# A change to a kernel

A Trainium2 kernel in raw Bass. Each change is traced through the code before it is run; then its result is given, and at the end why.

## The inputs

From the reference program:

~~~python
D_MODEL = 1024
BATCH = 1
SEQ = 256
DEPTH = 2
HEAD_DIM = 64
MOBA_HEADS = 8
MOBA_BLOCK = 256
MOBA_TOPK = 3
SB_HEADS = 8
MLA_HEADS = 8
MLA_Q_LORA = 256
MLA_KV_LORA = 128
MLA_NOPE = 64
MLA_ROPE = 32
MLA_V = 64
MLA_QK = MLA_NOPE + MLA_ROPE
ROPE_THETA = 500000.0
PARTIAL_ROT = HEAD_DIM // 4
Q_BLOCK = 128
D_FF = 2816
N_BRANCH = 3
BRANCH_W = 512
N_SUB = 3
EPS = 1e-6
MOBA_W = MOBA_HEADS * HEAD_DIM
SB_W = SB_HEADS * HEAD_DIM
SPLIT_1 = 3 * MOBA_W
SPLIT_2 = SPLIT_1 + 3 * SB_W
SPLIT_3 = SPLIT_2 + MLA_Q_LORA
SPLIT_4 = SPLIT_3 + MLA_KV_LORA
SPLIT_5 = SPLIT_4 + MLA_ROPE
N_IN = SPLIT_5 + N_BRANCH * D_MODEL
ROPE_THETA_2 = 10000.0
NORM_EPS = 1e-6
BIG = 1e9
NSA_HEADS = 8
NSA_KV_GROUPS = 2
NSA_HEADS_PER_GROUP = NSA_HEADS // NSA_KV_GROUPS
CMP_BLOCK = 32
CMP_STRIDE = 16
CMP_HIDDEN = 256
SLC_BLOCK = 64
SLC_TOPK = 16
WINDOW = 512
NSA_WIDTH = NSA_HEADS * HEAD_DIM
NSA_KV_WIDTH = NSA_KV_GROUPS * HEAD_DIM
DIFF_HEADS = 4
DIFF_QK_WIDTH = DIFF_HEADS * 2 * HEAD_DIM
def setup_inputs(seed=0):
    out = dict(first_inputs(seed))
    for name, value in second_inputs(seed + 1).items():
        if name != "x":
            out[name + "_2"] = value
    return out
def setup_inputs(seed=0):
    import zlib
    import numpy as np
    out = dict(_drawn_inputs(seed))
    spreads = {}
    factors = {'mla_q_norm': 4.281,
     'cmp_pos_k_2': 25.289,
     'cmp_k_w2_2': 2.675,
     'cmp_pos_v_2': 5.178,
     'diff_lq1_2': 4.712,
     'diff_lk1_2': 8.0,
     'diff_lq2_2': 3.483,
     'diff_lk2_2': 8.0,
     'diff_subln_2': 4.208,
     'sgu_norm_2': 8.0,
     'b_merge_2': 8.0,
     'sgu_b_2': 3.443,
     'ffn_norm_2': 2.92}
    for name, (base, spread) in spreads.items():
        noise = np.random.default_rng([zlib.crc32(name.encode()), seed]).standard_normal(out[name].shape)
        drawn = base * np.exp(spread * noise) if base else spread * noise
        out[name] = __import__('jax').numpy.asarray(drawn.astype(out[name].dtype))
    for name, factor in factors.items():
        out[name] = (out[name] * factor).astype(out[name].dtype)
    return out
~~~

## The kernel

This version passes the check below. Parts that the changes do not touch are left out, as marked.

~~~python
import math
from collections import Counter
from contextlib import ExitStack, contextmanager
import numpy as np
import concourse.bass as bass
from concourse import mybir
F32 = mybir.dt.float32
F32R = mybir.dt.float32r
I32 = mybir.dt.int32
ALU = mybir.AluOpType
ACT = mybir.ActivationFunctionType
AX = mybir.AxisListType
P = 128
S = 256
D = 1024
KD = D // P
DEPTH = 2
# ... lines 18 to 21 left out
TW = 2048
RING = 3
# ... lines 24 to 35 left out
ADA_PER_SUB = 24
ADA_UNITS = DEPTH * 3 * ADA_PER_SUB
# ... lines 38 to 66 left out
LAYER1 = {
# ... lines 68 to 107 left out
class Tally:
    def __init__(self, eng, sems):
        self.eng, self.sems, self.n, self.loops = eng, sems, Counter(), []
# ... lines 111 to 116 left out
    def counts(self, name):
        self.n[name] += 1
        return self.sems[name], UNIT.get(name, 1)
    def next(self, name, k=1):
        self.n[name] += k
        return self.sems[name], self.value(name, self.n[name])
    def nth(self, name, n):
        assert n >= 1, (name, n)
        return self.sems[name], self.value(name, n)
    @contextmanager
    def loop(self, count, per):
        before = Counter(self.n)
        with self.eng.Fori(0, count) as turn:
            self.loops.append((turn, per))
            yield turn
            self.loops.pop()
        for name in set(self.n) | set(per):
            made = self.n[name] - before[name]
            assert made in (0, per.get(name, 0)), (name, made)
            if made or not self.loops:
                self.n[name] = before[name] + per.get(name, 0) * count
def build(nc, w, ada, xin, cin, posin, const_in, block1_in, par1_in, block2_in, norms2_in, final_in, out):
    ctx = ExitStack()
    with ctx:
        def sb(name, shape, dt=F32):
            return ctx.enter_context(nc.sbuf_tensor(name, [P] + list(shape), dt))
        raw = sb("raw", [RING, TW])
        whi = sb("whi", [RING, TW], F32R)
# ... lines 145 to 152 left out
        ff = sb("ff", [4, S])
        adat = sb("adat", [2, D])
        cact = sb("cact", [D])
        merged = sb("merged", [KD, S])
        set_a = sb("set_a", [20, S])
        set_b = sb("set_b", [12, S])
        bufA = sb("bufA", [2, 384])
        bufB = sb("bufB", [2, 384])
# ... lines 161 to 163 left out
        tables2 = sb("tables2", [2, S])
        const = sb("const", [N_CONST])
        blk = sb("blk", [max(N_BLOCK1, N_BLOCK2)])
        par1_all = sb("par1_all", [DEPTH * N_PAR1])
        par1 = sb("par1", [N_PAR1])
        norms2_all = sb("norms2_all", [DEPTH * 16])
# ... lines 170 to 175 left out
        modc = sb("modc", [3, 24])
# ... lines 177 to 189 left out
        ps = ctx.enter_context(nc.psum_tensor("ps", [P, 8, 512], F32))
        def c(name, rows=P):
            a, b = CONSTS[name]
            return const[0:rows, a:b]
# ... lines 194 to 205 left out
        g_row = set_b[:, 4:8, :].rearrange("p c s -> p (c s)")
        h32 = merged
        H_BANK = (6, 7, 0, 1)
        final_row = adat[:, 0, :]
        ident = c("ident")
        stat = ps[:, 6, :].rearrange("p (c s) -> p c s", c=2)
        names = ["raw_full0", "raw_full1", "raw_full2", "hi_ready", "lo_ready", "tile_used",
                 "ada_full0", "ada_full1", "ada_used", "c_ready", "block1_over", "gt_ready", "first_used",
# ... lines 214 to 222 left out
                 "ct_ready", "ct_out", "rstd_ready", "vsum_ready", "ug_ready", "vr_ready", "oh_ready", "ol_ready",
                 "vs_ready", "sg_ready", "gh_pre", "gh_ready", "gl_ready", "lam_pre", "lam_exp",
                 "ang_ready", "tab_ready", "mix_done", "part_ready",
                 "xb32_ready", "hx_ready", "vq_ready", "odt_ready", "wt_ready"]
# ... lines 227 to 233 stand in the diff
        s_blk1 = ctx.enter_context(nc.semaphore("s_blk1"))
        s_blk2 = ctx.enter_context(nc.semaphore("s_blk2"))
        s_fnorm = ctx.enter_context(nc.semaphore("s_fnorm"))
        s_final = ctx.enter_context(nc.semaphore("s_final"))
        s_out = ctx.enter_context(nc.semaphore("s_out"))
        block = ctx.enter_context(nc.Block())
# ... lines 240 to 244 left out
        vb = set_b[:, 8:12, :].rearrange("p (t c) s -> p t (c s)", t=2)
        vm = set_a[:, 16:20, :].rearrange("p (t c) s -> p t (c s)", t=2)
        def q_sb(h, lo, hi):
            return set_b[64 * (h % 2):64 * (h % 2) + 64, h // 2, lo:hi]
        def k_sb(h, lo, hi):
            return set_b[64 * (h % 2):64 * (h % 2) + 64, 4 + h // 2, lo:hi]
# ... lines 251 to 254 left out
        pos_in = bufC[:, 0, 0:S].bitcast(I32)
        cq_raw = set_a[:, 12:15, :]
        kr = merged[64:96, 7, :]
        gs = ff[:, :, :]
        a32 = ff[:, 2:4, :]
        gate_sum = set_b[:, 0:2, :]
        up_sum = set_b[:, 2:4, :]
# ... lines 262 to 270 left out
        pcT = merged[0:N_CMP, :, :].rearrange("p a (b t) -> p (a b) t", b=2)
# ... lines 272 to 274 left out
        u_act = set_a[:, 0:4, :]
        vg = set_a[:, 4:8, :].rearrange("p (t c) s -> p t (c s)", t=2)
        hid = bufC[0:32, 0, 0:256]
# ... lines 278 to 288 stand in the diff
                self.turns, self.values, self.pair_units = turns, values, pair_units
                self.rows, self.double_turn, self.fused = rows, double_turn, fused
        def head_values(v, h, kb):
# ... lines 292 to 298 left out
                       lambda u: (64 * (u // 2 % 2), 64 * (u // 2 % 2) + 64), True)
        diff = Instance(q_sb, k_sb, 8, HD ** -0.5, 4, lambda u, kb: vb[:, kb, 128 * u:128 * u + 128], 1,
                        lambda u: (0, 128), False, fused=True)
# ... lines 302 to 314 stand in the diff
                    sp.wait_ge(sems["lo_ready"], turn * RING + j + 1)
                    sp.dma_start(raw[:, j, :], w[bass.ds(turn * RING + (RING + j), 1), :, :]
                                 .rearrange("a p n -> p (a n)")).then_inc(sems[f"raw_full{j}"], 16)
            for i in range(4):
                t, at = i // 2, slice(i % 2 * 512, i % 2 * 512 + 512)
                sp.wait_ge(s_final, i + 1)
                sp.dma_start(out[:, t, at], res[:, t, at]).then_inc(s_out, 16)
            sp.wait_ge(s_out, 64)
        @block.tensor
        def _(pe):
            T = Tally(pe, sems)
# ... lines 326 to 328 left out
            def blocks(out_ap, pairs, start=True, stop=True, skip=False):
                last = None
                for i, (sh, sl, mh, ml) in enumerate(pairs):
# ... lines 332 to 336 left out
            def tile():
                slot = T.n["lo_ready"] % RING
# ... lines 339 to 349 left out
            def features(bank, slot, width=256, nk=KD, chunks=2):
                if fresh_h[0]:
                    for k in range(KD):
                        pe.wait_ge(*T.next("h_ready"))
                        for i in range(chunks):
                            col = k * width + i * P
                            last = blocks(ps[:, bank, i * S:(i + 1) * S],
                                          [(whi[:, slot, col:col + P], wlo[:, slot, col:col + P],
# ... lines 358 to 361 left out
                for i in range(chunks):
                    last = blocks(ps[:, bank, i * S:(i + 1) * S],
                                  [(whi[:, slot, k * width + i * P:k * width + (i + 1) * P],
# ... lines 365 to 367 left out
            def tokens(bank, slot):
                for t in range(2):
                    last = blocks(ps[:, bank, t * S:(t + 1) * S],
                                  [(hhi[:, k, t * P:(t + 1) * P], hlo[:, k, t * P:(t + 1) * P],
                                    whi[:, slot, k * S:(k + 1) * S], wlo[:, slot, k * S:(k + 1) * S])
# ... lines 373 to 515 left out
            def output_projection(gate=None):
                def rows(slot, lower, c, t):
                    return blocks(ps[:, 2 * t + c, :],
                                  [(hhi[:, 4 * lower + k, t * P:(t + 1) * P], hlo[:, 4 * lower + k, t * P:(t + 1) * P],
                                    whi[:, slot, k * 512:(k + 1) * 512], wlo[:, slot, k * 512:(k + 1) * 512])
# ... lines 521 to 536 left out
            def features_wide(bank, slot):
                order = [(i, k) for k in range(KD) for i in range(2)] if fresh_h[0] else \
                    [(i, k) for i in range(2) for k in range(KD)]
                for i, k in order:
# ... lines 541 to 543 left out
                    mm(ps[:, bank + i, :].rearrange("p (a s) -> p a s", a=2), whi[:, slot, col:col + P],
# ... lines 545 to 557 left out
            def down(parity, first=False, end=False, gate=None):
# ... lines 559 to 562 left out
                for c_ in range(2):
                    for t in range(2):
                        last = blocks(ps[:, 2 * t + c_, :],
                                      [(yhi[:, parity, cc, t * P:(t + 1) * P], ylo[:, parity, cc, t * P:(t + 1) * P],
                                        whi[:, slot, cc * D + c_ * 512:cc * D + (c_ + 1) * 512],
                                        wlo[:, slot, cc * D + c_ * 512:cc * D + (c_ + 1) * 512]) for cc in range(2)],
# ... lines 569 to 572 left out
            def ffn(gate=None):
# ... lines 574 to 576 left out
                with T.loop((NJ - 3) // 2, FFN_BODY):
                    for parity in (1, 0):
                        gate_up()
                        down(parity)
                gate_up()
                down(1)
# ... lines 583 to 595 stand in the diff
                        pe.wait_ge(*T.nth("pj_out", T.n["fills"] - 1))
                        rotate(c1("perm_moba"), set_a[:, 2 * i - 2:2 * i, :], ps[:, 6, :])
                project("tokens")
                pe.wait_ge(*T.nth("pj_out", T.n["fills"] - 1))
# ... lines 600 to 603 left out
                def beside_moba(s):
                    if s < 4:
                        project("features")
                    elif s < 6:
                        project("tokens")
                    elif s == 6:
                        project("features")
                    elif s == 7:
# ... lines 612 to 617 left out
                def beside_sticks(s):
                    if s == 0:
                        slot = tile()
                        bank = open_fill()
                        blocks(ps[0:96, bank, 0:S], [(whi[:, slot, k * 96:(k + 1) * 96],
# ... lines 623 to 632 left out
                    elif s in (1, 3, 6, 7):
# ... lines 634 to 636 left out
                    elif s == 2:
                        slot = tile()
                        wait_h(3)
                        for i in range(4):
                            bank = open_fill()
                            for j in range(2):
                                col = (2 * i + j) * MLA_QK
                                last = blocks(ps[0:96, bank, j * S:(j + 1) * S],
                                              [(whi[:, slot, k * 768 + col:k * 768 + col + MLA_QK],
# ... lines 646 to 651 left out
                    elif s == 4:
                        slot = tile()
                        for i in range(4):
                            bank = open_fill()
                            for j in range(2):
                                col = (2 * i + j) * P
                                last = blocks(ps[:, bank, j * S:(j + 1) * S],
                                              [(whi[:, slot, col:col + P], wlo[:, slot, col:col + P],
# ... lines 660 to 697 left out
            with T.loop(DEPTH, LAYER2) as layer:
                pe.wait_ge(s_blk2, layer * 16 + 16)
# ... lines 700 to 838 left out
        def _(act):
            T = Tally(act, sems)
            A = nc.scalar.activation
            def split_high():
                k = T.n["hi_ready"]
                slot = k % RING
                act.wait_ge(*T.next(f"raw_full{slot}"))
                if k - (RING - 1) >= 1:
                    act.wait_ge(*T.nth("tile_used", k - (RING - 1)))
                A(whi[:, slot, :], raw[:, slot, :], ACT.Copy).then_inc(*T.counts("hi_ready"))
            def split_ahead():
                if T.n["hi_ready"] < T.n["tile_used"] + RING:
# ... lines 851 to 860 left out
            def take(dst, scale=1.0, rows=P):
                A(dst, taken(rows).rearrange("p (a s) -> p a s", a=2) if len(dst.shape) == 3 else taken(rows),
                  ACT.Copy, scale=scale).then_inc(*T.counts("pj_out"))
# ... lines 864 to 901 left out
            def unit_rows(order):
                for t, c_ in order:
                    x_square(t, c_)
                    if (t, c_) == (0, 1):
                        row_root(x_sums, 0, 2, r_x, T.counts("x_rms"))
                row_root(x_sums, 1, 3, r_x, T.counts("x_rms"), "xsq_ready")
                act.drain()
                A(unit_x[:, 1, side(0)], x[:, 1, side(0)], ACT.Copy, scale=r_x[:, 1:2]).then_inc(*T.counts("u1_ready"))
# ... lines 910 to 937 left out
            def pair_taken(dst, n_units):
                T.n["o_ready"] += n_units
                act.wait_ge(*T.nth("o_ready", T.n["o_ready"]))
                A(dst, ps[:, 3, 0:S], ACT.Copy).then_inc(*T.counts("yhi_ready"))
# ... lines 942 to 949 left out
            def turned(ins, u, o0):
# ... lines 951 to 954 left out
                A(bufC[:, u % 2, :], ps[:, bank, 0:384], ACT.Copy).then_inc(*T.counts("pt_ready"))
# ... lines 956 to 970 left out
            def sticks(n, beside):
                r0, o0 = T.n["r_ready"], T.n["o_ready"]
                for s in range(HEADS + 3):
                    split_ahead()
                    if 2 <= s <= HEADS + 1:
# ... lines 976 to 979 left out
                        A(bufC[:, u % 2, :], bufA[:, u % 2, :], ACT.Exp).then_inc(*T.counts("w_ready"))
# ... lines 981 to 1014 left out
            def merged_part(half):
                act.wait_ge(*T.nth("m_free", T.n["gates"] // 2 - 1 + half))
                A(hhi[:, 4 * half:4 * half + 4, :], merged[:, 4 * half:4 * half + 4, :], ACT.Copy, scale=0.5)\
# ... lines 1018 to 1030 left out
            def last_tile_done(more):
                if more is None:
                    split_ahead()
                else:
                    with act.If(more):
                        split_ahead()
            def ffn(plain, more=None):
                def gate_up():
# ... lines 1039 to 1041 left out
                    A(gate_sum, ps[:, 4:6, S:2 * S], ACT.Copy).then_inc(*T.counts("gb_ready"))
# ... lines 1043 to 1046 left out
                    A(up_sum, ps[:, 6:8, S:2 * S], ACT.Copy).then_inc(*T.counts("ub_ready"))
# ... lines 1048 to 1050 left out
                with T.loop((NJ - 3) // 2, FFN_BODY):
                    for _ in range(2):
                        gate_up()
                        tile_done(False)
                gate_up()
                use_ln_exp()
                last_tile_done(more)
# ... lines 1058 to 1078 stand in the diff
                    tile_done()
                    take(set_a[:, 2 * i:2 * i + 2, :])
                for i in range(2):
                    tile_done()
                    take(va[:, :, i * S:(i + 1) * S])
                def beside_moba(s):
# ... lines 1085 to 1087 left out
                    if s < 4:
                        take(set_b[:, 2 * s:2 * s + 2, :], scale=HD ** -0.5 if s < 2 else 1.0)
                    elif s < 6:
                        take(vb[:, :, (s - 4) * S:(s - 3) * S])
                    elif s == 6:
                        take(cq_raw[:, 0:2, :])
                    else:
                        A(cq_raw[:, 2, :], taken()[:, 0:S], ACT.Copy).then_inc(*T.counts("pj_out"))
                attend(moba, 0, beside_moba)
                def beside_sticks(s):
                    if s == 0:
# ... lines 1099 to 1102 left out
                        A(kr, ps[64:96, 4 + T.n["pj_out"] % 2, 0:S], ACT.Copy).then_inc(*T.counts("pj_out"))
                        for i in range(3):
                            act.wait_ge(*T.next("t2_ready"))
                            A(smallhi[:, i * S:(i + 1) * S], set_a[:, 4 + i, :], ACT.Copy)\
                                .then_inc(*T.counts("hh_ready"))
                    elif s in (1, 3, 5, 6, 7, 8):
                        merge_step({1: 0, 3: 1, 5: 2, 6: 0, 7: 1, 8: 2}[s], 0, s // 6, True)
                    elif s == 2:
# ... lines 1111 to 1116 left out
                    elif s == 4:
# ... lines 1118 to 1136 left out
            with T.loop(DEPTH, LAYER2) as layer:
                sublayer_begin(norms2[:, 0:8])
                act.wait_ge(s_blk2, layer * 16 + 16)
# ... lines 1140 to 1164 left out
                def aux(dst, src):
                    act.wait_ge(*T.next("aux_ready"))
                    A(dst, src, ACT.Copy).then_inc(*T.counts("aux_out"))
# ... lines 1168 to 1171 left out
                for kind in range(2):
                    act.wait_ge(*T.next("xb32_ready"))
                    A(smallhi[:, 0:480], xb32, ACT.Copy).then_inc(*T.counts("hx_ready"))
# ... lines 1175 to 1188 left out
                A(merged[0:N_CMP, :, :].rearrange("p a b -> p (a b)"), ps[0:N_CMP, 0:4, :].rearrange("p a b -> p (a b)"),
                  ACT.Copy).then_inc(*T.counts("ct_out"))
# ... lines 1191 to 1231 left out
                for half in range(2):
                    for k in range(3):
                        merge_step(k, 1, half)
                    if half == 0:
                        act.wait_ge(*T.next("gh_pre"))
                        A(yhi[:, 0, :, :], set_b[:, 0:4, :], ACT.Copy).then_inc(*T.counts("gh_ready"))
# ... lines 1238 to 1241 left out
                ffn(True, layer < DEPTH - 1)
        @block.vector
        def _(v):
            T = Tally(v, sems)
            tt, ts, stt = nc.vector.tensor_tensor, nc.vector.tensor_scalar, nc.vector.scalar_tensor_tensor
# ... lines 1247 to 1253 left out
            def split_low():
                slot = T.n["lo_ready"] % RING
                v.wait_ge(*T.next("hi_ready"))
                tt(wlo[:, slot, :], raw[:, slot, :], whi[:, slot, :].bitcast(F32), ALU.subtract)\
                    .then_inc(*T.counts("lo_ready"))
            def tile_done(wait=True):
                if T.n["lo_ready"] < T.n["tile_used"] + RING:
                    split_low()
# ... lines 1262 to 1265 left out
            def ada_unit(out_ap):
                slot = T.n["ada_used"] % 2
                v.wait_ge(*T.next(f"ada_full{slot}"))
                nc.vector.tensor_tensor_reduce(adat[:, slot, :], adat[:, slot, :], cact[:, :], 1.0, 0.0,
                                               ALU.mult, ALU.add, out_ap).then_inc(*T.counts("ada_used"))
            def shift_scale(s):
                v.drain()
                tt(modf[:, s, 0:16], modc[:, s, 0:16], p1("ada_b", 24 * s, 16), ALU.add)
                v.drain()
                stt(out=modf[:, s, 8:16], in0=modf[:, s, 8:16], scalar=1.0, in1=p1("norm_pre", 8 * s, 8),
                    op0=ALU.add, op1=ALU.mult)
                v.drain()
            def gate_of(s, weight):
                v.drain()
                tt(modf[:, s, 16:24], modc[:, s, 16:24], p1("ada_b", 24 * s + 16, 8), ALU.add)
                v.drain()
                stt(out=modf[:, s, 16:24], in0=modf[:, s, 16:24], scalar=1.0, in1=p1("norm_post", 8 * s, 8),
                    op0=ALU.add, op1=ALU.mult)
                if weight != 1.0:
                    v.drain()
                    ts(modf[:, s, 16:24], modf[:, s, 16:24], weight, None, ALU.mult)
# ... lines 1287 to 1294 left out
            def add_result(t, ready):
                v.drain()
                v.wait_ge(*T.next(ready))
                for c_ in range(2):
                    last = stt(out=x[:, t, side(c_)], in0=res[:, t, side(c_)], scalar=r_res[:, t:t + 1],
                               in1=x[:, t, side(c_)], op0=ALU.mult, op1=ALU.add)
                    if (t, c_) != (1, 1):
                        last.then_inc(*T.counts("x_ready"))
            def add_plain(t, c_, done):
                v.wait_ge(*T.next(done))
# ... lines 1305 to 1315 stand in the diff
                    ts(unit_x[:, t, side(c_)], x[:, t, side(c_)], r_x[:, t:t + 1], None, ALU.mult)\
                        .then_inc(*T.counts("u_ready"))
            def take_gate():
                v.wait_ge(*T.next("grow_out"))
                nc.vector.tensor_copy(g_row, ps[:, 4:6, :].rearrange("p b s -> p (b s)"))
            def sublayer_end(plain, dones):
                if plain:
                    for i, (t, c_) in enumerate(((0, 0), (1, 0), (0, 1), (1, 1))):
                        add_plain(t, c_, dones[i])
                else:
                    for name in dones:
                        T.n[name] += 1
                    v.drain()
                    gated(0, 0)
                    gated(1, 0)
                    gated(0, 1)
# ... lines 1332 to 1337 stand in the diff
                    v.wait_ge(*T.next("t2_ready"))
                    nc.vector.tensor_copy(hhi[:, m, :], h32[:, m, :])
                    v.drain()
                    tt(hlo[:, m, :], h32[:, m, :], hhi[:, m, :].bitcast(F32), ALU.subtract)\
                        .then_inc(*T.counts("h_ready"))
                split_low()
# ... lines 1344 to 1347 left out
            def rope(dst, src, rot, cos, sin, scratch):
# ... lines 1349 to 1352 left out
                tt(dst, dst, scratch, ALU.add).then_inc(*T.counts("rope_done"))
                v.drain()
            rot6 = ps[:, 6, :].rearrange("p (c s) -> p c s", c=2)
            def masks(ins, u, e0):
# ... lines 1357 to 1361 left out
                for i, (a, b, m) in enumerate(((0, 128, c("negmask")[:, 128:256]), (128, 384, c("negmask")))):
                    last = nc.vector.tensor_tensor_reduce(bufA[:, u % 2, a:b], ps[:, bank, a:b], m, -ins.scale, 3e38,
                                                          ALU.add, ALU.min, nmax[:, u % 2, i:i + 1])
                last.then_inc(*T.counts("sm_ready"))
            def norms(ins, u, factor):
# ... lines 1367 to 1373 left out
                elif ins.fused and u % 2:
                    ts(r, r, lam[:, 4:5], None, ALU.mult)
                    v.drain()
                for i, (a, b) in enumerate(((0, 128), (128, 384))):
                    if ins.fused and u % 2:
                        last = stt(out=bufB[:, 0, a:b], in0=bufB[:, 1, a:b], scalar=r[:, i:i + 1],
                                   in1=bufB[:, 0, a:b], op0=ALU.mult, op1=ALU.add)
                    else:
                        last = ts(bufB[:, u % 2, a:b], bufB[:, u % 2, a:b], r[:, i:i + 1], None, ALU.mult)
                if not ins.fused or u % 2:
                    last.then_inc(*T.counts("p_ready"))
            def pair_low(n, pair):
                v.wait_ge(*T.next("yhi_ready"))
                tt(ylo[:, n % 2, pair, :], ps[:, 3, 0:S],
                   yhi[:, n % 2, pair, :].bitcast(F32), ALU.subtract).then_inc(*T.counts("y_ready"))
# ... lines 1389 to 1404 left out
            def sticks(n, beside):
                w0 = T.n["w_ready"]
                for s in range(HEADS + 3):
# ... lines 1408 to 1419 left out
                    if 1 <= s <= HEADS:
                        u = s - 1
                        v.wait_ge(*T.next("l_ready"))
                        stt(out=bufB[:, u % 2, :], in0=bufA[:, u % 2, :], scalar=0.0, in1=bufB[:, u % 2, :],
                            op0=ALU.max, op1=ALU.add).then_inc(*T.counts("sp_ready"))
# ... lines 1425 to 1429 left out
            def merge_step(k, n, half, later=False):
# ... lines 1431 to 1443 left out
                else:
                    stt(out=gs[:, :, :], in0=gs[:, :, :], scalar=1.0, in1=branch, op0=ALU.add, op1=ALU.mult)
                    v.drain()
                    tt(m, m, gs[:, :, :], ALU.add).then_inc(*T.counts("m_free"))
# ... lines 1448 to 1474 left out
            def last_tile_done(more):
                if more is None:
                    split_low()
                else:
                    apart()
                    with v.If(more):
                        split_low()
            def ffn(ada_units=0, ada_if=None, after=lambda: None, more=None, plain=False):
                chunk = [0]
                modulations = modc[:, :, :].rearrange("p a b -> p (a b)")
# ... lines 1485 to 1487 left out
                def ada(step, turn=None, count=ada_units):
# ... lines 1489 to 1501 left out
                    else:
                        apart()
                        with v.If(ada_if):
                            units()
                def gate_up():
# ... lines 1507 to 1509 left out
                    tt(gate_sum, gate_sum, ps[:, 4:6, 0:S], ALU.add).then_inc(*T.counts("ga_ready"))
# ... lines 1511 to 1513 left out
                    tt(up_sum, up_sum, ps[:, 6:8, 0:S], ALU.add).then_inc(*T.counts("ua_ready"))
# ... lines 1515 to 1522 left out
                    tt(ylo[:, parity, 0:2, :], a32, yhi[:, parity, 0:2, :].bitcast(F32), ALU.subtract)\
# ... lines 1524 to 1526 left out
                ada(0)
                gate_up()
                tile_done(False)
                ada(1)
                extra = {3: ADA_BESIDE_1, 2: ADA_BESIDE_2, 0: {}}[ada_units]
                with T.loop((NJ - 3) // 2, {**FFN_BODY, **extra}) as turn:
                    for i in range(2):
                        gate_up()
                        tile_done(False)
                        ada(2 + i, turn)
                after()
                gate_up()
                last_tile_done(more)
                T.n["tile_used"] += 1
                ada(10, count=2)
                if not plain:
# ... lines 1543 to 1586 stand in the diff
            with T.loop(DEPTH, LAYER1) as layer:
                nc.vector.tensor_copy(par1[:, :], par1_all[:, bass.ds(layer * N_PAR1, N_PAR1)])
                shift_scale(0)
                new_gain()
                ts(gate_b[:, 0:24], p1("b_gate"), 0.5, None, ALU.mult)
# ... lines 1592 to 1597 stand in the diff
                        rope(set_a[:, 2 * i - 2:2 * i, :], set_a[:, 2 * i - 2:2 * i, :], rot6, over(cos1, 2),
                             over(sin1, 2), rstd[:, :, :])
                tile_done(False)
                rope(set_a[:, 6:8, :], set_a[:, 6:8, :], rot6, over(cos1, 2), over(sin1, 2), rstd[:, :, :])
# ... lines 1602 to 1612 left out
                def beside_sticks(s):
                    if s == 0:
# ... lines 1615 to 1618 left out
                        for i in range(3):
                            g = p1("q_norm", i, 1) if i < 2 else p1("kv_norm")
                            stt(out=set_a[:, 4 + i, :], in0=cq_raw[:, i, :], scalar=g, in1=rstd[:, i // 2, :],
                                op0=ALU.mult, op1=ALU.mult).then_inc(*T.counts("t2_ready"))
                        v.drain()
                        for i in range(3):
                            v.wait_ge(*T.next("hh_ready"))
                            tt(smalllo[:, i * S:(i + 1) * S], set_a[:, 4 + i, :],
                               smallhi[:, i * S:(i + 1) * S].bitcast(F32), ALU.subtract)\
                                .then_inc(*T.counts("h_ready"))
                    elif s in (1, 3, 5, 6, 7, 8):
# ... lines 1630 to 1632 left out
                    elif s == 2:
# ... lines 1634 to 1638 left out
                    elif s == 4:
# ... lines 1640 to 1654 left out
                ffn(ada_units=2, ada_if=layer < DEPTH - 1, after=lambda: (gate_of(2, 0.5), new_gate()))
            v.nop().then_inc(*T.counts("block1_over"))
            v.wait_ge(*T.next("tab_ready"))
            cos2, sin2 = tables2[:, 0, :], tables2[:, 1, :]
            with T.loop(DEPTH, LAYER2) as layer:
                nc.vector.tensor_copy(norms2[:, :], norms2_all[:, bass.ds(layer * 16, 16)])
                nc.vector.tensor_copy(lam[:, 6:8], c("lam_init")[:, bass.ds(layer * 2, 2)])
# ... lines 1662 to 1664 left out
                v.wait_ge(s_blk2, layer * 16 + 16)
# ... lines 1666 to 1717 left out
                tt(l15, l15, over(cml[:, 0, :], N_CMP, 2), ALU.subtract).then_inc(*T.counts("cs_ready"))
# ... lines 1719 to 1734 left out
                def beside_nsa(s):
                    if s in (3, 5, 7, 9):
                        q_ = set_b[:, s - 3:s - 1, :]
# ... lines 1738 to 1743 left out
                def beside_diff(s):
# ... lines 1745 to 1747 left out
                    elif s < 10:
# ... lines 1749 to 1751 left out
                tt(rsum[:, 0, :], esum[:, :, 0], esum[:, :, 1], ALU.add).then_inc(*T.counts("vsum_ready"))
                T.n["sq_ready"] += 2
                split_low()
# ... lines 1755 to 1760 left out
                for t in range(2):
                    last = ts(vg[:, t, :], vg[:, t, :], rsum[:, 0, t:t + 1], None, ALU.mult)
                last.then_inc(*T.counts("vs_ready"))
                for i in range(4):
                    v.wait_ge(*T.next("oh_ready"))
                    last = stt(out=ylo[:, 1, i, :], in0=odt[:, i, :], scalar=lam[:, 5:6],
                               in1=yhi[:, 1, i, :].bitcast(F32), op0=ALU.mult, op1=ALU.subtract)
# ... lines 1768 to 1770 left out
                for g in range(4):
                    stt(out=set_b[:, g, :].rearrange("p (n t) -> p n t", n=2),
                        in0=sg[:, g, :].rearrange("p (n t) -> p n t", n=2), scalar=c2("sgu_norm")[:, g:g + 1],
                        in1=over(c2("sgu_b")[:, g * P:(g + 1) * P], 2), op0=ALU.mult, op1=ALU.add)
                v.drain()
                v.wait_ge(*T.next("ug_ready"))
                tt(set_b[:, 0:4, :], set_b[:, 0:4, :], u_act, ALU.mult).then_inc(*T.counts("gh_pre"))
                v.drain()
                for half in range(2):
                    for k in range(3):
                        merge_step(k, 1, half)
                    if half == 0:
                        v.wait_ge(*T.next("gh_ready"))
                        tt(ylo[:, 0, :, :], set_b[:, 0:4, :], yhi[:, 0, :, :].bitcast(F32), ALU.subtract)\
# ... lines 1785 to 1789 left out
                ffn(more=layer < DEPTH - 1, plain=True)
            v.drain()
            v.wait_ge(s_fnorm, 16)
            v.wait_ge(*T.nth("u1_ready", T.n["u_ready"] // 3))
            for t in range(2):
                for c_ in range(2):
# ... lines 1796 to 1809 stand in the diff
                    g.dma_start(adat[:, i, :], ada[bass.ds(turn * 2 + (18 + i), 1), :, :]
                                .rearrange("a p n -> p (a n)")).then_inc(sems[f"ada_full{i}"], 16)
            g.wait_ge(sems["ada_used"], ADA_UNITS - 16)
            g.dma_start(final_row, final_in.partition_broadcast(P)).then_inc(s_fnorm, 16)
            g.wait_ge(sems["block1_over"], 1)
            for l in range(DEPTH):
                if l:
                    g.wait_ge(sems["mix_done"], l)
# ... lines 1818 to 1820 left out
                g.affine_select(out=wt, in_=wt, compare_op=ALU.is_ge, fill=0.0, base=0, pattern=[[0, 4], [1, P]],
                                channel_multiplier=-1).then_inc(sems["wt_ready"], 1)
PI2 = (6.28125, 2029.0 / 2 ** 20, 2 * math.pi - 6.28125 - 2029.0 / 2 ** 20)
ROUND = 1.5 * 2.0 ** 23
def constants():
# ... lines 1826 to 1832 left out
    put(c, CONSTS, "inv1024", 1.0 / D)
# ... lines 1834 to 1843 left out
    put(c, CONSTS, "invf", inv[i % half][:, None])
    put(c, CONSTS, "rsign", np.where(i % HD < half, -1.0, 1.0)[:, None])
    put(c, CONSTS, "lam_init", np.array([v for l in range(DEPTH)
                                         for v in (0.8 - 0.6 * math.exp(-0.3 * l), 1 - (0.8 - 0.6 * math.exp(-0.3 * l)))]))
# ... lines 1848 to 1855 left out
    def rotation(n_rot, size, start):
        h = n_rot // 2
        fr = np.power(f(500000.0), -np.arange(0, n_rot, 2, dtype=f) / f(n_rot)).astype(f)
        ang = (np.arange(S, dtype=f)[:, None] * fr[None, :]).astype(f)
        cos, sin = np.cos(ang).astype(f).T, np.sin(ang).astype(f).T
# ... lines 1861 to 1953 left out
def kernel(**inputs):
# ... lines 1955 to 1958 left out
    ada = inp["ada_w"].reshape(DEPTH, D, 3 * ADA_PER_SUB, P).transpose(0, 2, 3, 1).reshape(ADA_UNITS, P, D)
# ... lines 1960 to 1991 left out
~~~

## The check

Each version is built for the chip and then run in the instruction-level simulator with its race detector on. The run must end, and the outputs must be finite and agree with the reference within bounds. A version can fail by a data race, a semaphore race, a deadlock, NaN or inf, wrong values, a read of memory that it has not written, or a refusal by the build. The simulator fills memory that was never written with NaN and refuses most reads of bytes that still belong to an earlier tile.

## Change 1, to the kernel above

~~~diff
--- before.py
+++ after.py
@@ -227,7 +227,7 @@
         sems = {n: ctx.enter_context(nc.semaphore(n)) for n in names}
         s_load = ctx.enter_context(nc.semaphore("s_load"))
         s_x = ctx.enter_context(nc.semaphore("s_x"))
-        s_first = [ctx.enter_context(nc.semaphore(f"s_first{i}")) for i in range(4)]
+        s_first = [ctx.enter_context(nc.semaphore(f"s_first{i}")) for i in range(16)]
         s_c = ctx.enter_context(nc.semaphore("s_c"))
         s_const = ctx.enter_context(nc.semaphore("s_const"))
         s_pos = ctx.enter_context(nc.semaphore("s_pos"))
@@ -278,11 +278,12 @@
         gT = bufC[0:32, 1, 0:256]
         xb32 = bufA[:, :, :].rearrange("p a b -> p (a b)")[:, 0:480]
         cmpl = bufB[:, 0, 0:240]
-        first_ada = [raw[:, i // 2, (i % 2) * D:(i % 2 + 1) * D] for i in range(6)]
+        first_ada = [raw[:, 1 + i // 2, (i % 2) * D:(i % 2 + 1) * D] for i in range(4)]
         first_ada += [t.rearrange("p a s -> p (a s)") for t in
-                      (set_b[:, 0:4, :], set_b[:, 4:8, :], set_b[:, 8:12, :], set_a[:, 8:12, :], set_a[:, 12:16, :],
-                       set_a[:, 16:20, :], merged[:, 0:4, :], merged[:, 4:8, :], ff[:, :, :])]
-        first_ada += [adat[:, 1, :]]
+                      (set_b[:, 0:4, :], set_b[:, 4:8, :], set_b[:, 8:12, :], set_a[:, 16:20, :],
+                       merged[:, 0:4, :], merged[:, 4:8, :], ff[:, :, :])]
+        first_ada += [adat[:, 0, :], adat[:, 1, :]]
+        first_ada += [first_ada[2], first_ada[3], first_ada[4]]
         class Instance:
             def __init__(self, q, k, units, scale, turns, values, pair_units, rows, double_turn, fused=False):
                 self.q, self.k, self.units, self.scale = q, k, units, scale
@@ -302,13 +303,16 @@
         @block.sync
         def _(sp):
             sp.dma_start(cact[:, :], cin.partition_broadcast(P)).then_inc(s_c, 16)
-            for i in range(0, 4):
-                sp.dma_start(first_ada[i], ada[i]).then_inc(s_first[i // 4], 16)
-            sp.dma_start(x[:, :, :], xin).then_inc(s_x, 16)
-            for i in range(8, 12):
-                sp.dma_start(first_ada[i], ada[i]).then_inc(s_first[i // 4], 16)
-            for j in range(RING):
-                sp.wait_ge(sems["first_used"], 2 * j + 2)
+            for i in (0, 3):
+                sp.dma_start(first_ada[i], ada[i]).then_inc(s_first[i], 16)
+            sp.dma_start(raw[:, 0, :], w[0]).then_inc(sems["raw_full0"], 16)
+            for i in (6, 9, 12):
+                sp.dma_start(first_ada[i], ada[i]).then_inc(s_first[i], 16)
+            for i in (13, 14, 15):
+                sp.wait_ge(sems["first_used"], i - 10)
+                sp.dma_start(first_ada[i], ada[i]).then_inc(s_first[i], 16)
+            for j, used in ((1, 2), (2, 15)):
+                sp.wait_ge(sems["first_used"], used)
                 sp.dma_start(raw[:, j, :], w[j]).then_inc(sems[f"raw_full{j}"], 16)
             with sp.Fori(0, N_TILES // RING - 1) as turn:
                 for j in range(RING):
@@ -583,13 +587,13 @@
                 down(0, end=True, gate=gate)
                 turn_rows()
             pe.wait_ge(s_const, 16)
-            pe.wait_ge(s_blk1, 32)
             turn_rows()
             with T.loop(DEPTH, LAYER1):
                 fresh_h[0] = True
                 ffn(0)
                 fresh_h[0] = True
                 free6[0] = None
+                pe.wait_ge(s_blk1, 32)
                 for i in range(4):
                     project("features")
                     if i:
@@ -1058,21 +1062,23 @@
                 T.n["tile_used"] += 1
                 last_tile_done(more)
                 sublayer_end(plain, ("bank_done", "bank_done", "bank_done", "tile_used"))
-            act.dma_start(pos_in, posin.partition_broadcast(P)).then_inc(s_pos, 16)
             act.dma_start(const[:, :], const_in).then_inc(s_const, 16)
-            for i in (*range(4, 8), *range(12, 16)):
-                act.dma_start(first_ada[i], ada[i]).then_inc(s_first[i // 4], 16)
+            for i in (1, 2, 4, 5, 7, 8, 10, 11):
+                act.dma_start(first_ada[i], ada[i]).then_inc(s_first[i], 16)
             act.wait_ge(s_const, 16)
             act.wait_ge(s_c, 16)
             A(cact[:, :], cact[:, :], ACT.Silu).then_inc(*T.counts("c_ready"))
-            act.wait_ge(*T.next("ang_ready"))
-            A(tables2[:, :, :], tables2[:, :, :], ACT.Sin).then_inc(*T.counts("tab_ready"))
             use_ln_exp()
             unit_rows(((0, 0), (1, 0), (0, 1)))
             split_high()
-            split_high()
-            with T.loop(DEPTH, LAYER1):
+            act.wait_ge(*T.next("ang_ready"))
+            A(tables2[:, :, :], tables2[:, :, :], ACT.Sin).then_inc(*T.counts("tab_ready"))
+            T.n["hi_ready"] += 1
+            with T.loop(DEPTH, LAYER1) as layer:
                 sublayer_begin(modf[:, 0, 8:16], modf[:, 0, 0:8])
+                with act.If(layer < 1):
+                    act.wait_ge(sems["raw_full1"], 16)
+                    A(whi[:, 1, :], raw[:, 1, :], ACT.Copy).then_inc(sems["hi_ready"], 1)
                 ffn(False)
                 sublayer_begin(modf[:, 1, 8:16], modf[:, 1, 0:8])
                 for i in range(4):
@@ -1305,11 +1311,12 @@
                 last = tt(x[:, t, side(c_)], x[:, t, side(c_)], ps[:, 2 * t + c_, :], ALU.add)
                 if (t, c_) != (1, 1):
                     last.then_inc(*T.counts("x_ready"))
-            def unit_rows():
+            def square_last():
                 v.drain()
                 last = x[:, 1, side(1)]
                 nc.vector.tensor_tensor_reduce(res[:, 1, side(1)], last, last, 1.0, 0.0, ALU.mult, ALU.add,
                                                x_sums[:, 1, 1:2]).then_inc(*T.counts("xsq_ready"))
+            def unit_rows():
                 for t, c_ in ((0, 0), (0, 1), (1, 1)):
                     if (t, c_) != (0, 1):
                         v.wait_ge(*T.next("x_rms"))
@@ -1332,6 +1339,7 @@
                     add_result(0, "ga_rms")
                     gated(1, 1)
                     add_result(1, "gb_rms")
+                square_last()
                 unit_rows()
             def sublayer_begin():
                 for m in range(KD):
@@ -1543,44 +1551,20 @@
                     take_gate()
                 sublayer_end(plain, ("bank_done", "bank_done", "bank_done", "tile_used"))
             v.wait_ge(s_const, 16)
-            v.wait_ge(s_pos, 16)
-            posf, ang, kf = bufA[:, 0, 0:S], bufA[:, 1, 0:S], bufB[:, 0, 0:S]
-            nc.vector.tensor_copy(posf, pos_in[:, :])
-            v.drain()
-            ts(ang, posf, c("invf"), None, ALU.mult)
-            v.drain()
-            for i, quarter in enumerate((0.25, 0.0)):
-                ts(kf, ang, 1.0 / (2 * math.pi), quarter, ALU.mult, ALU.add)
-                v.drain()
-                ts(kf, kf, ROUND, ROUND, ALU.add, ALU.subtract)
-                v.drain()
-                r = tables2[:, i, :]
-                stt(out=r, in0=kf, scalar=-PI2[0], in1=ang, op0=ALU.mult, op1=ALU.add)
-                v.drain()
-                stt(out=r, in0=kf, scalar=-PI2[1], in1=r, op0=ALU.mult, op1=ALU.add)
-                v.drain()
-                stt(out=r, in0=kf, scalar=-PI2[2], in1=r, op0=ALU.mult, op1=ALU.add)
-                v.drain()
-                if i == 0:
-                    ts(r, r, math.pi / 2, None, ALU.add)
-                else:
-                    ts(r, r, c("rsign"), None, ALU.mult)
-                v.drain()
-                last = ts(r, r, -3.1415925, 3.1415925, ALU.max, ALU.min)
-            last.then_inc(*T.counts("ang_ready"))
             v.wait_ge(*T.next("c_ready"))
             for i in range(16):
-                if i % 4 == 0:
-                    v.wait_ge(s_first[i // 4], 64)
-                if i == 4:
+                v.wait_ge(s_first[i], 16)
+                nc.vector.tensor_tensor_reduce(first_ada[i], first_ada[i], cact[:, :], 1.0, 0.0, ALU.mult, ALU.add,
+                                               modc[:, 0, i:i + 1]).then_inc(*T.counts("first_used"))
+                if i == 3:
                     v.wait_ge(s_x, 16)
                     for j in range(3):
                         v.nop().then_inc(*T.counts("x_ready"))
-                nc.vector.tensor_tensor_reduce(first_ada[i], first_ada[i], cact[:, :], 1.0, 0.0, ALU.mult, ALU.add,
-                                               modc[:, 0, i:i + 1]).then_inc(*T.counts("first_used"))
-            unit_rows()
-            split_low()
-            v.wait_ge(s_blk1, 32)
+                    square_last()
+                elif i == 9:
+                    split_low()
+                elif i == 11:
+                    unit_rows()
             v.wait_ge(s_load, 16 * N_LOADS)
             cos1, sin1 = tables[:, 0, :], tables[:, 1, :]
             cosm, sinm = tables[64:96, 2, :], tables[64:96, 3, :]
@@ -1592,6 +1576,7 @@
                 sublayer_begin()
                 ffn(ada_units=3, after=lambda: (gate_of(0, 0.5), new_gate(), shift_scale(1), new_gain()))
                 sublayer_begin()
+                v.wait_ge(s_blk1, 32)
                 for i in range(4):
                     tile_done(False)
                     if i:
@@ -1796,14 +1781,42 @@
                     tt(res[:, t, side(c_)], unit_x[:, t, side(c_)], final_row[:, side(c_)], ALU.mult).then_inc(s_final, 1)
         @block.gpsimd
         def _(g):
+            g.dma_start(x[:, :, :], xin).then_inc(s_x, 16)
+            g.dma_start(pos_in, posin.partition_broadcast(P)).then_inc(s_pos, 16)
             g.dma_start(par1_all[:, :], par1_in).then_inc(s_load, 16)
             g.dma_start(norms2_all[:, :], norms2_in[:, 0:16 * DEPTH]).then_inc(s_load, 16)
+            g.wait_ge(s_const, 16)
+            g.wait_ge(s_pos, 16)
+            posf, ang, kf = bufA[:, 0, 0:S], bufA[:, 1, 0:S], bufB[:, 0, 0:S]
+            g.tensor_copy(posf, pos_in[:, :])
+            g.drain()
+            g.tensor_scalar(ang, posf, c("invf"), None, ALU.mult)
+            g.drain()
+            for i, quarter in enumerate((0.25, 0.0)):
+                g.tensor_scalar(kf, ang, 1.0 / (2 * math.pi), quarter, ALU.mult, ALU.add)
+                g.drain()
+                g.tensor_scalar(kf, kf, ROUND, ROUND, ALU.add, ALU.subtract)
+                g.drain()
+                r = tables2[:, i, :]
+                g.scalar_tensor_tensor(out=r, in0=kf, scalar=-PI2[0], in1=ang, op0=ALU.mult, op1=ALU.add)
+                g.drain()
+                g.scalar_tensor_tensor(out=r, in0=kf, scalar=-PI2[1], in1=r, op0=ALU.mult, op1=ALU.add)
+                g.drain()
+                g.scalar_tensor_tensor(out=r, in0=kf, scalar=-PI2[2], in1=r, op0=ALU.mult, op1=ALU.add)
+                g.drain()
+                if i == 0:
+                    g.tensor_scalar(r, r, math.pi / 2, None, ALU.add)
+                else:
+                    g.tensor_scalar(r, r, c("rsign"), None, ALU.mult)
+                g.drain()
+                last = g.tensor_scalar(r, r, -3.1415925, 3.1415925, ALU.max, ALU.min)
+            last.then_inc(sems["ang_ready"], 1)
+            g.wait_ge(sems["first_used"], 16)
+            for i in range(2):
+                g.dma_start(adat[:, i, :], ada[16 + i]).then_inc(sems[f"ada_full{i}"], 16)
             g.dma_start(tables[:, :, :], block1_in[:, N_BLOCK1:N_BLOCK1 + 4 * S]
                         .rearrange("p (a s) -> p a s", a=4)).then_inc(s_blk1, 16)
             g.dma_start(blk[:, 0:N_BLOCK1], block1_in[:, 0:N_BLOCK1]).then_inc(s_blk1, 16)
-            g.wait_ge(sems["first_used"], 16)
-            for i in range(2):
-                g.dma_start(adat[:, i, :], ada[16 + i]).then_inc(sems[f"ada_full{i}"], 16)
             with g.Fori(0, (ADA_UNITS - 16) // 2 - 1) as turn:
                 for i in range(2):
                     g.wait_ge(sems["ada_used"], turn * 2 + i + 1)
~~~

### Trace

1. The hunks in order.
 - `s_first` grows from 4 to 16 semaphores.
 - `first_ada` is re-listed: raw slots 1 and 2, set_b, `set_a[:, 16:20, :]`, merged, ff, both adat rows, then three reused places.
 - sync: ada rows 0, 3, 6, 9, 12 and 13 to 15; `w[0]` to raw slot 0 at once; slots 1 and 2 after `first_used` 2 and 15.
 - tensor: the `s_blk1` wait moves after the first `ffn(0)`.
 - scalar: eight ada loads; one `split_high()` instead of two; Sin later; `T.n["hi_ready"] += 1`; a conditional split of slot 1 in the loop.
 - vector: `square_last` leaves `unit_rows`; the angle code goes; the 16-row loop is interleaved; `s_blk1` moves.
 - gpsimd: loads x and pos, computes angles in bufA, bufB and tables2, then loads adat before the block1 data.

2. `first_ada` by index: 0 and 1 are raw slot 1 halves; 2 and 3 raw slot 2 halves; 4, 5, 6 set_b; 7 `set_a[:, 16:20, :]`; 8 and 9 merged; 10 ff; 11 and 12 adat 0 and 1; 13, 14, 15 repeat places 2, 3, 4. All 16 have a DMA: sync 0, 3, 6, 9, 12, 13, 14, 15, scalar 1, 2, 4, 5, 7, 8, 10, 11. Each has its own semaphore reaching 16, as the Trainium skill's DMA page advises for transfers in flight.

3. Can a reload overwrite a row not yet reduced? Row 13 goes to place 2 after `first_used` 3, which the reduction of row 2 makes. Row 14 waits for 4, row 15 for 5; both match. `w[1]` into slot 1 waits for 2, after rows 0 and 1. `w[2]` into slot 2 waits for 15, after rows 13 and 14. gpsimd refills adat after 16. Every reuse is closed by its own count.

4. Does the vector loop stall? At i=3 it waits for `s_x`, posts three `x_ready`, and issues `square_last()`, which posts `xsq_ready`. Scalar's `unit_rows` needs these, plus c_ready work issued before it. At i=9 `split_low()` waits for `hi_ready` 1; scalar makes it in its single `split_high()`, on `raw_full0` 16 from the early `w[0]` load. Scalar needs nothing later from vector before that. At i=11 `unit_rows()` waits for `x_rms`, which is already on the way. No cycle shows. The place of `res` and `unit_x` is in left-out lines; `set_a[:, 8:16, :]` has left the list.

5. The angle code on gpsimd: operands are SBUF, none in PSUM. `s_const` and `s_pos` are waited for before `const` and `pos_in` are read. Each step works within its own partitions and a `g.drain()` stands between steps. Scalar's Sin waits for `ang_ready`, incremented once by `last`. The vector's later use of bufA comes in attention, downstream of scalar work issued after that wait, so it follows through scalar. The `s_blk1` waits on tensor and vector stand before the first `rotate` and `rope`, where the tables and `perm_moba` are printed as read.

6. Now scalar's conditional split. Is `hi_ready` bookkeeping consistent? Before the loop one real increment is made, and `T.n["hi_ready"]` is 1, then 2 by the added line. In layer 0 the `act.If(layer < 1)` body waits for `raw_full1` 16, writes `whi[:, 1, :]` and increments `hi_ready` to 2. In layer 1 the body is skipped. The tally holds 2 at entry, as with two splits before, so the loop's `per` check sees no extra increment. The vector's `split_low()` in `sublayer_begin` waits for 2 and gets it.

7. The old second `split_high()` did more than count `hi_ready`. It ran `act.wait_ge(*T.next(f"raw_full{slot}"))` with slot 1, and `next` does `self.n[name] += k`, so `T.n["raw_full1"]` became 1. In the new text the wait is `act.wait_ge(sems["raw_full1"], 16)`, a direct one, and the added line raises only `hi_ready`. Does any printed line add to `T.n["raw_full1"]`? The scalar prologue holds `T.n["hi_ready"] += 1` and nothing for `raw_full1`. So it enters the loop at 0.

8. The next splits by hand, in layer 0.
 - k=2: slot 2, `T.next("raw_full2")` is the first, value 16, tile 2. Right.
 - k=3: slot 0, `raw_full0` was 1, becomes 2, value 32, tile 3. Right.
 - k=4: slot 1, `raw_full1` was 0, becomes 1, value 16. Tile 4 is the second load of slot 1 and ends at 32. The wait asks for 16, which `w[1]` already gave.
 - k=7: slot 1 asks for 32, where 48 is due. One load short from then on: a loop adds `per * count`, which does not mend an offset, and later layers keep it.

9. Does another wait order the k=4 read of `raw[:, 1, :]` after the DMA? `split_high` also waits `T.nth("tile_used", k - (RING - 1))`, which is `tile_used` 2. That says tensor finished tile 1. The reload on sync waits for `lo_ready` 0*3+1+1 = 2 and then issues `sp.dma_start(raw[:, 1, :], w[4])`, incrementing `raw_full1` by 16 at its end. `tile_used` 2 comes after `lo_ready` 2, so the DMA may have been issued, but nothing makes it complete. The Trainium skill's DMA page states that only the full completion increment tells that the data has landed. Nothing else on scalar waits for that load: its `raw_full0` and `raw_full2` waits are for other transfers, and that page says completion is not FIFO per issuing engine. The read by `A(whi[:, 1, :], raw[:, 1, :], ACT.Copy)` and the DMA write to the same 8 KiB per partition are unordered.

10. The vector side does not help: `split_low` reads raw slot 1 after `hi_ready`, so it inherits the missing order. If the copy ran early, `whi` would hold tile 1 or a mixture, and values could also be wrong; slot 1's old bytes are finite, so NaN is not the first sign. The unordered access itself exists whatever the timing.

11. Weighing: the reloads, the interleaved loop and the gpsimd angles close by their counts. The left-out lines of `sublayer_begin` do not touch the finding unless one raises `raw_full1`, and nothing printed suggests it. The short `raw_full1` wait holds on every schedule, first at tile 4, so a data race on `raw[:, 1, :]` between the weight DMA and scalar's split is forecast, ahead of wrong values.

Verdict before the run: it fails with a data race (chance of passing: 6 in 100).

### Result

The version was refused by the build.

~~~text
ValueError: I-11991: Engine Pool is invalid for TensorScalarPtr instruction. Must be DVE. A scalar_tensor_tensor runs only on the Vector engine (DVE), and the compiler refuses the program. Use nc.vector.scalar_tensor_tensor
  line 2001, in kernel: build(nc, *args)
  line 1782, in build: @block.gpsimd
  line 1801, in _: g.scalar_tensor_tensor(out=r, in0=kf, scalar=-PI2[0], in1=ang, op0=ALU.mult, op1=ALU.add)
~~~

## Trying a fix

The build refuses the program because Pool may not run `scalar_tensor_tensor`; the message calls the instruction TensorScalarPtr and demands DVE. Line 1801 is the `-PI2[0]` step, one of three such calls per turn of the angle loop that the change moved from vector to gpsimd. Pool accepted the earlier `tensor_copy` and `tensor_scalar` calls, the `c("invf")` one included. A repair that keeps these steps on gpsimd can multiply and add in two instructions, with scratch and drains. `posf` is dead once `ang` exists, so it holds the product without new memory, and the angles stay on gpsimd. The refusal also hid the fault of steps 7 to 9: the second `split_high()` raised `raw_full1` in the tally, its replacement raises only `hi_ready`. That count is restored too.

~~~diff
--- before.py
+++ after.py
@@ -1075,4 +1075,5 @@
             A(tables2[:, :, :], tables2[:, :, :], ACT.Sin).then_inc(*T.counts("tab_ready"))
             T.n["hi_ready"] += 1
+            T.n["raw_full1"] += 1
             with T.loop(DEPTH, LAYER1) as layer:
                 sublayer_begin(modf[:, 0, 8:16], modf[:, 0, 0:8])
@@ -1799,10 +1800,9 @@
                 g.drain()
                 r = tables2[:, i, :]
-                g.scalar_tensor_tensor(out=r, in0=kf, scalar=-PI2[0], in1=ang, op0=ALU.mult, op1=ALU.add)
-                g.drain()
-                g.scalar_tensor_tensor(out=r, in0=kf, scalar=-PI2[1], in1=r, op0=ALU.mult, op1=ALU.add)
-                g.drain()
-                g.scalar_tensor_tensor(out=r, in0=kf, scalar=-PI2[2], in1=r, op0=ALU.mult, op1=ALU.add)
-                g.drain()
+                for part, base in zip(PI2, (ang, r, r)):
+                    g.tensor_scalar(posf, kf, -part, None, ALU.mult)
+                    g.drain()
+                    g.tensor_tensor(r, posf, base, ALU.add)
+                    g.drain()
                 if i == 0:
                     g.tensor_scalar(r, r, math.pi / 2, None, ALU.add)
~~~

No `scalar_tensor_tensor` is left on gpsimd, and the two-step form keeps the order of multiply and add, with a drain before each reuse of `posf`. `raw_full1` enters the loop at 1, so tile 4 waits for 32. Remaining risks are Pool refusing another form, such as the max and min clamp, and an overlap of the now concurrent prologue in left-out lines. These weigh less than the two faults closed. Chance of passing: 69 in 100.

The patched version passed the check.

The run confirms that Pool takes the product and the sum as two instructions, with the angles still on gpsimd; the patched version was not run on a chip. The patch cures the fault and gives up no part of the change. The `raw_full1` line was not tested alone, so its need rests on steps 7 to 9.

## Why change 1 failed

The deciding rule, which comes from the message, is that this operation belongs to one engine, wherever its operands lie. Before the change the same three lines were `stt(...)`, with `stt` bound to `nc.vector.scalar_tensor_tensor`, so they were on the engine that the message demands. The second rule is the tally's: a direct wait on `sems["raw_full1"]` leaves `T.n["raw_full1"]` as it was, and later waits are computed from that count.

On a chip. The build refuses this version, so no program exists and nothing reaches a chip.

The trace in hindsight. Step 5 went wrong by omission. It cleared the gpsimd code with "operands are SBUF, none in PSUM" and the drains, as if an operation legal on vector were legal on Pool by its memory alone. The printed diff turns `stt` on `nc.vector` into `g.scalar_tensor_tensor`; those calls needed a check of engine support, and without one the step should have stayed open.

Steps 7 to 9 name a second fault by the printed lines, and the patched version restores that count. The refusal came before any simulation, so no run showed the race. Step 11 carried the omission of step 5 on when it counted the gpsimd angles as closed, and so it forecast the race although a build refusal comes first.

To carry over. When a block of elementwise code moves from the vector engine to gpsimd, check each operation by name for support on Pool, `scalar_tensor_tensor` above all, besides checking that its operands are in SBUF. When a helper that counts a semaphore is replaced by a direct wait, check that every count it advanced is advanced elsewhere.
